# A change to a kernel

A Trainium2 kernel in raw Bass. Each change is traced through the code before it is run; then its result is given, and at the end why.

## The inputs

From the reference program:

~~~python
D_MODEL = 1024
BATCH = 1
SEQ = 512
DEPTH = 1
EPS = 1e-6
D_MIX = D_MODEL
GLA_HEADS = 4
GLA_DK = 64
GLA_DV = 128
GLA_WIDTH = GLA_HEADS * GLA_DV
GLA_QK_WIDTH = GLA_HEADS * GLA_DK
GLA_GATE_RANK = 16
GLA_GATE_NORMALIZER = 16.0
GLA_CHUNK = 64
SSD_HEADS = 8
SSD_HEAD_DIM = 64
SSD_WIDTH = SSD_HEADS * SSD_HEAD_DIM
SSD_GROUPS = 2
SSD_STATE = 64
SSD_CONV = 4
SSD_CHUNK = 128
SSD_BC_WIDTH = SSD_GROUPS * SSD_STATE
SSD_CONV_DIM = SSD_WIDTH + 2 * SSD_BC_WIDTH
IN_SIZES = (GLA_QK_WIDTH, GLA_QK_WIDTH, GLA_WIDTH, GLA_GATE_RANK, GLA_WIDTH,
            SSD_WIDTH, SSD_CONV_DIM, SSD_HEADS)
IN_TOTAL = (2 * GLA_QK_WIDTH + 2 * GLA_WIDTH + GLA_GATE_RANK
            + SSD_WIDTH + SSD_CONV_DIM + SSD_HEADS)
PEER_HEADS = 8
PEER_KEYS = 128
PEER_EXPERTS = PEER_KEYS * PEER_KEYS
PEER_TOPK = 16
PEER_DQ = 256
PEER_HALF = PEER_DQ // 2
PEER_BLOCK = 128
DEPTH_2 = 2
CHUNK = 64
N_A_LAYERS = DEPTH_2 // 2
N_B_LAYERS = DEPTH_2 - N_A_LAYERS
GMLP_BLOCK = 128
LN_EPS = 1e-5
def setup_inputs(seed=0):
    out = dict(first_inputs(seed))
    for name, value in second_inputs(seed + 1).items():
        if name != "x":
            out[name + "_2"] = value
    return out
def setup_inputs(seed=0):
    import zlib
    import numpy as np
    out = dict(_drawn_inputs(seed))
    spreads = {}
    factors = {'gla_norm_w': 3.313,
     'a_ln_b_2': 6.16,
     'ssd_conv_b': 3.333,
     'ssd_norm_w': 4.134,
     'norm_ffn_w': 3.382}
    for name, (base, spread) in spreads.items():
        noise = np.random.default_rng([zlib.crc32(name.encode()), seed]).standard_normal(out[name].shape)
        drawn = base * np.exp(spread * noise) if base else spread * noise
        out[name] = jnp.asarray(drawn.astype(out[name].dtype))
    for name, factor in factors.items():
        out[name] = (out[name] * factor).astype(out[name].dtype)
    return out
~~~

## The kernel

This version passes the check below. Parts that the changes do not touch are left out, as marked.

~~~python
import numpy as np
import concourse.bass as bass
from concourse import mybir
from contextlib import ExitStack
F32 = mybir.dt.float32
F32R = mybir.dt.float32r
I32 = mybir.dt.int32
U32 = mybir.dt.uint32
ALU = mybir.AluOpType
ACT = mybir.ActivationFunctionType
AX = mybir.AxisListType
T = 512
WR = 4
EPS = 1e-6
LN_EPS = 1e-5
NEG = -3.0e38
COLS = {}
_n = 0
for _name, _k in (("mix", 8), ("ffn", 8), ("fin", 8), ("g2", 64), ("kv", 8), ("glab", 2), ("glan", 1),
                  ("cw", 24), ("cb", 6), ("dskip", 4), ("ssdn", 4), ("dtb", 1), ("alog", 1)):
    COLS[_name] = _n
    _n += _k
NVEC = _n
class Lane:
    def __init__(self, sem):
        self.sem, self.count, self.items = sem, 0, []
    def put(self, fns, after, sem=None, by=1):
        if sem is None:
            self.count += 1
            token = (self.sem, self.count)
        else:
            token = None
        self.items.append((fns, after, sem or self.sem, by))
        return token
    def emit(self, eng):
        seen = {}
        for fns, after, sem, by in self.items:
            for s, v in after:
                if seen.get(s.name, 0) < v:
                    seen[s.name] = v
                    eng.wait_ge(s, v)
            for fn in fns[:-1]:
                fn(eng)
            last = fns[-1]
            if last is not None:
                last(eng).then_inc(sem, by)
class Ring:
    def __init__(self, bufs):
        self.bufs, self.free, self.at = bufs, [[] for _ in bufs], 0
    def take(self):
        i = self.at % len(self.bufs)
        self.at += 1
        return i, self.bufs[i], list(self.free[i])
    def release(self, i, *tokens):
        self.free[i] = list(tokens)
def build_program(nc, A, out):
    ctx = ExitStack()
    def sb(name, shape, dt=F32, scope=None):
        return (scope or ctx).enter_context(nc.sbuf_tensor(name, shape, dt))
    def sem(name):
        return ctx.enter_context(nc.semaphore(name))
    pe_l, act_l, dve_l, pool_l, sp_l = (Lane(sem(n)) for n in ("s_pe", "s_act", "s_dve", "s_pool", "s_sp"))
    def pe(fns, *after):
        return pe_l.put(fns if isinstance(fns, list) else [fns], after)
    def act(fn, *after):
        return act_l.put([fn], after)
    def dve(fn, *after):
        return dve_l.put([fn], after)
    after_part = []
    def pool(fn, *after):
        t = pool_l.put([fn], (*after, *after_part))
        after_part.clear()
        return t
    def pool_part(fn, *after):
        t = pool(fn, *after, (pool_l.sem, pool_l.count))
        after_part.append(t)
        return t
    dma_counts = {}
    def dma(dst, src, s, *after, lane=None):
        (lane or sp_l).put([lambda e: e.dma_start(dst, src)], after, sem=s, by=16)
        dma_counts[s.name] = dma_counts.get(s.name, 0) + 16
        return s, dma_counts[s.name]
    def lasts():
        return [(l.sem, l.count) for l in (pe_l, act_l, dve_l, pool_l) if l.count]
    gA = nc.dram_tensor("gA_scratch", (128, 128, T), F32, kind="Internal").ap()
    gG = nc.dram_tensor("gG_scratch", (128, 128, T), F32, kind="Internal").ap()
    hT = sb("hT", [128, 8, T])
    Xh = sb("Xh", [128, 8, T], F32R)
    Xl = sb("Xl", [128, 8, T], F32R)
    wraw = sb("wraw", [128, 4, 1024])
    wh = sb("wh", [128, WR, 1024], F32R)
    wl = sb("wl", [128, WR, 1024], F32R)
    tmpb = sb("tmpb", [128, 4, T])
    sqb = sb("sqb", [128, 2, T])
    sqacc = sb("sqacc", [128, T])
    rsb = sb("rsb", [128, 3, T])
    rst4 = sb("rst4", [128, 3, 4])
    stdb = sb("stdb", [128, T])
    ident = sb("ident", [128, 128])
    ones = sb("ones", [128, 128])
    iota = sb("iota", [128, 128])
    vec = sb("vec", [128, NVEC])
    ps = [ctx.enter_context(nc.psum_tensor(f"ps{i}", [128, T], F32)) for i in range(8)]
    def col(name, i=0, lo=0, hi=128):
        c = COLS[name] + i
        return vec[lo:hi, c:c + 1]
    tmp = Ring([tmpb[:, i, :] for i in range(4)])
    sq = Ring([sqb[:, i, :] for i in range(2)])
    banks = Ring(ps)
    s_in = sem("s_in")
    d_vec = dma(vec[:, :], A["vec"], s_in)
    c0 = pool(lambda e: e.memset(ident[:, :], 0.0))
    c_ident = pool(lambda e: e.affine_select(out=ident[:, :], in_=ident[:, :], compare_op=ALU.not_equal, fill=1.0,
                                             base=0, pattern=[[-1, 128]], channel_multiplier=1), c0)
# ... lines 115 to 127 left out
    def load_tile():
        n = state["dma"]
        if n < len(tiles):
            after = w_ready.get(n - 4, ())
            raw_ready[n] = dma(wraw[:, n % 4, :], tiles[n], wsem[n % 4], *after)
            state["dma"] += 1
    def split_tile():
        n = state["split"]
        if n >= len(tiles):
            return
        r, s = n % 4, n % WR
        free = w_used.get(n - WR, ())
        th = act(lambda e: e.activation(wh[:, s, :], wraw[:, r, :], ACT.Copy), raw_ready[n], *free)
        tl = pool(lambda e: e.tensor_tensor(wl[:, s, :], wraw[:, r, :], wh[:, s, :].bitcast(F32), ALU.subtract),
                  raw_ready[n], th, *free)
        w_ready[n] = (th, tl)
        state["split"] += 1
        load_tile()
    def next_tile():
        n = state["use"]
        state["use"] += 1
        return n, n % WR, w_ready[n]
    def tile_used(n, token):
        w_used[n] = (token,)
        split_tile()
    xt = A["xT"].rearrange("(c p) t -> p c t", p=128)
    htoks = []
    for i in range(4):
        if i == 1:
            load_tile()
            load_tile()
        htoks += [(dma(hT[:, 2 * i:2 * i + 2, :], xt[:, 2 * i:2 * i + 2, :], sem(f"s_x{i}")),)] * 2
    def three(o, ah, al, bh, bl, start, stop):
        return [lambda e: e.matmul(o, ah, bh, start=start, stop=False),
                lambda e: e.matmul(o, ah, bl, start=False, stop=False),
                lambda e: e.matmul(o, al, bh, start=False, stop=stop)]
    def linear(m_tiles, ready, evac, tiles_each=1, xh=None, xl=None, kcs=8, side=None, between=None, first=1, ring=None,
               late=None, warm=False):
        xh, xl, ring = xh or Xh, xl or Xl, ring or banks
        m, last, held = 0, None, []
        while m < m_tiles:
            group = first if m == 0 else 1
            if warm and m == m_tiles - 1:
                sqrt_next()
            bs = [ring.take() for _ in range(group)]
            for q in range(tiles_each):
                ws = [next_tile() for _ in range(group)]
                per = kcs // tiles_each
                for k in range(per):
                    kc = q * per + k
                    for (b, bank, free), (n, s, wtok) in zip(bs, ws):
                        last = pe(three(bank[:, :], wh[:, s, k * 128:(k + 1) * 128], wl[:, s, k * 128:(k + 1) * 128],
                                        xh[:, kc, :], xl[:, kc, :], kc == 0, kc == kcs - 1),
                                  *wtok, *free, *ready[kc])
                        if k == per - 1:
                            tile_used(n, last)
                    if between is not None:
                        between()
            held += [(m + i, b, bank, last) for i, (b, bank, free) in enumerate(bs)]
            m += group
            if late is not None and m < 4:
                continue
            if late is not None:
                late()
                late = None
            for i, b, bank, tok in held:
                ring.release(b, *evac(i, bank, tok))
                if side is not None:
                    side(i)
            held = []
        return last
    def linear_tok(ntiles, ready, evac, late=None):
        last = None
        for half in range(ntiles // 4):
            bs = [banks.take() for _ in range(4)]
            for q in range(4):
# ... lines 204 to 216 left out
        return last
    def split_x(c, src, tok, after, use_pool):
        th = act(lambda e: e.activation(Xh[:, c, :], src, ACT.Copy), tok, *after)
        eng = pool if use_pool else dve
        tl = eng(lambda e: e.tensor_tensor(Xl[:, c, :], src, Xh[:, c, :].bitcast(F32), ALU.subtract), th, tok, *after)
        return th, tl
    acc_free = []
    rs_used = [[], []]
    rs_count = [0]
    def sum_add(st, src, *toks):
        if not st:
            t = act(lambda e: e.activation(sqacc[:, :], src, ACT.Square), *toks, *acc_free)
            st.append(t)
            return t
        j, buf, free = sq.take()
        ts = act(lambda e: e.activation(buf, src, ACT.Square), *toks, *free)
        t = dve(lambda e: e.tensor_tensor(sqacc[:, :], sqacc[:, :], buf, ALU.add), ts, st[-1])
        sq.release(j, t)
        st.append(t)
        return ts
    def sum_done(st, scale, fixed=False, tokens=False):
        nonlocal acc_free
        i = 2 if fixed else rs_count[0] % 2
        used = [] if fixed else rs_used[i]
        rs = rsb[:, i, :]
        b, bank, free = banks.take()
# ... lines 243 to 261 left out
    RS, RS4, norm_tok = rsb[:, 2, :], rst4[:, 2, :], {}
    def stage_norm(st, tokens=False):
        def late():
            _, norm_tok["t"], _, norm_tok["t4"] = sum_done(st, 1.0 / 1024, fixed=True, tokens=tokens)
        return late
    def sqrt_next():
        act(lambda e: e.activation(warmb[:, :], epsc[:, :], ACT.Sqrt), c_eps)
    warmb = sb("warmb", [128, 1])
    epsc = sb("epsc", [128, 1])
    c_eps = pool(lambda e: e.memset(epsc[:, :], EPS))
    def fold(c, src, toks, w, i0, after):
        j, buf, free = tmp.take()
        t = dve(lambda e: e.tensor_scalar(buf, src[:, c, :], col(w, i0 + c), None, ALU.mult), d_vec, *toks, *free)
        r = split_x(c, buf, t, after, c > 0)
        tmp.release(j, *r)
        return r
    def norm_split(src, toks, w, i0, rs, tr, after):
        ready = []
        for c in range(8):
            j, buf, free = tmp.take()
            t = dve(lambda e, b=buf, c=c: e.scalar_tensor_tensor(out=b, in0=src[:, c, :], scalar=col(w, i0 + c),
                                                                 in1=rs, op0=ALU.mult, op1=ALU.mult),
                    tr, d_vec, *toks[c], *free)
            r = split_x(c, buf, t, after, c % 2 == 0)
            tmp.release(j, *r)
            ready.append(r)
        return ready
    def add_norm_fold(m, st, w, i0, htoks, after, w2=None, i2=0, tokens=False):
        rs, tr, _, _ = sum_done(st, 1.0 / 1024)
        new, ready = [], []
# ... lines 292 to 304 left out
    for _ in range(2):
        load_tile()
    ready, st = [], []
# ... lines 308 to 311 left out
    for _ in range(2):
# ... lines 313 to 335 left out
    misc_tok = []
    def scaled(dst, bank, tok, *after):
        return dve(lambda e: e.tensor_tensor(dst, bank[:, :], RS, ALU.mult), tok, norm_tok["t"], *after)
    def silu(dst, bank, tok):
        j, buf, free = tmp.take()
        t = scaled(buf, bank, tok, *free)
        t2 = act(lambda e: e.activation(dst, buf, ACT.Silu), t)
        tmp.release(j, t2)
        return t2, t
    def evac_in(m, bank, tok):
        if m == 0:
            misc_tok.append(scaled(misc[:, :], bank, tok))
            return misc_tok
        if m < 3:
            q_tok[m - 1] = scaled(qT[:, m - 1, :], bank, tok)
            return [q_tok[m - 1]]
        k_tok[m - 3] = scaled(kT[:, m - 3, :], bank, tok)
        return [k_tok[m - 3]]
# ... lines 354 to 373 left out
    linear(5, ready, evac_in, first=2, late=stage_norm(st, True))
    def evac_v(half, tc, bank, tok):
        v_tok[tc] = dve(lambda e: e.tensor_scalar(vt[:, tc, :], bank[:, :], RS4[:, tc:tc + 1], None, ALU.mult),
                        tok, norm_tok["t4"])
        return [v_tok[tc]]
# ... lines 379 to 465 left out
        def att_make(h):
            m, r = h // 2, 64 * (h % 2)
            b, bank, free = banks.take()
            t = pe([lambda e, c=c: e.matmul(bank[:, c * 128:(c + 1) * 128], kin[r:r + 64, m, c * 128:(c + 1) * 128],
                                            qT[r:r + 64, m, c * 128:(c + 1) * 128], start=True, stop=True)
                    for c in range(4)], kin_tok[m], qin_tok[m], *free)
            j, ab, af = attr.take()
            for c in range(4):
                cs = slice(c * 128, c * 128 + 128)
                t2 = dve(lambda e, cs=cs: e.copy_predicated(ab[:, cs], gmask[:, :], bank[:, cs]), t, t_gm, t_att0, *af)
            banks.release(b, t2)
            made[h] = (j, ab, t2)
# ... lines 478 to 527 left out
        cs = slice(c * 128, c * 128 + 128)
# ... lines 529 to 532 left out
    x_free = linear(14, ready, evac_rest, side=lambda m: next(steps, None))
    for _ in steps:
# ... lines 535 to 538 left out
    fence = lasts()
# ... lines 540 to 553 left out
    LT = sb("LT", [128, 4, T], scope=ssd)
# ... lines 555 to 560 left out
    b, bank, free = banks.take()
    fns = []
    for tc in range(4):
        for k, src in ((0, y), (1, acT)):
# ... lines 565 to 573 left out
        b, bank, free = banks.take()
# ... lines 575 to 585 left out
        b, bank, free = banks.take()
# ... lines 587 to 598 left out
        b, bank, free = banks.take()
# ... lines 600 to 605 left out
        b, bank, free = banks.take()
# ... lines 607 to 625 left out
        b, bank, free = banks.take()
# ... lines 627 to 669 left out
    def ssd_gate(m, t):
        obank = obs[m][1]
        t1 = dve(lambda e: e.scalar_tensor_tensor(out=xs[:, m, :], in0=xs[:, m, :], scalar=col("dskip", m),
                                                  in1=obank[:, :], op0=ALU.mult, op1=ALU.add), t)
        banks.release(obs[m][0], t1)
        yz_tok[m] = dve(lambda e: e.tensor_tensor(zs[:, m, :], zs[:, m, :], xs[:, m, :], ALU.mult), t1, z_tok[m])
    def ssd_norm(g):
        st = []
        for m in (2 * g, 2 * g + 1):
            sum_add(st, zs[:, m, :], yz_tok[m])
        rs, tr, _, _ = sum_done(st, 1.0 / 256)
        for m in (2 * g, 2 * g + 1):
            ja, ya, fa = tmp.take()
            t2 = dve(lambda e, m=m, ya=ya: e.scalar_tensor_tensor(
                out=ya, in0=zs[:, m, :], scalar=col("ssdn", m), in1=rs, op0=ALU.mult, op1=ALU.mult), tr, *fa)
            mix_ready[4 + m] = split_x(4 + m, ya, t2, [x_free], m % 2 == 0)
            tmp.release(ja, *mix_ready[4 + m])
# ... lines 687 to 697 left out
    fence = lasts()
# ... lines 699 to 702 left out
    def evac_add(m, bank, tok):
        new[m] = (dve(lambda e: e.tensor_tensor(hT[:, m, :], hT[:, m, :], bank[:, :], ALU.add), tok, *htoks[m]),)
        sum_add(st, hT[:, m, :], *new[m])
        return list(new[m])
    x_free = linear(8, [mix_ready[c] for c in range(8)], evac_add, first=2, warm=True)
    htoks = [new[m] for m in range(8)]
    rs, tr, _, _ = sum_done(st, 1.0 / 1024)
    ready = norm_split(hT, htoks, "ffn", 0, rs, tr, [x_free])
    peer = ExitStack()
    iT = sb("iT", [128, 3, T], scope=peer)
    gl = sb("gl", [128, 4, T], scope=peer)
    top = ExitStack()
    qb = sb("qb", [128, 2, T], scope=top)
    kb = sb("kb", [128, 16, 128], scope=top)
    sS = sb("sS", [128, 3, T], scope=top)
    sR = sb("sR", [128, 4, 128], scope=top)
    tv = sb("tv", [128, 4, 16, 16], scope=top)
    ti = sb("ti", [128, 4, 16, 16], U32, scope=top)
    tif = sb("tif", [128, 2, 16, 16], scope=top)
    cand = sb("cand", [128, 2, 256], scope=top)
    cand2 = sb("cand2", [128, 2, 256], scope=top)
    bs_ = sb("bs_", [128, 4, 8, 16], scope=top)
    bp = sb("bp", [128, 4, 8, 16], U32, scope=top)
    bab = sb("bab", [128, 2, 128], U32, scope=top)
    baf = sb("baf", [128, 2, 128], scope=top)
    oh16 = sb("oh16", [128, 2, 2048], scope=top)
    slot = sb("slot", [128, 2, 3, 128], scope=top)
    den = sb("den", [128, 8], scope=top)
    qbr = Ring([qb[:, i, :] for i in range(2)])
    ssr = Ring([sS[:, i, :] for i in range(3)])
    srr = Ring([sR[:, i, :] for i in range(4)])
    t_kb = dma(kb[:, :, :], A["keysT"].rearrange("m p k -> p m k"), sem("s_kb"), *fence)
    top_tok = {}
    pend = []
    def evac_q_late(m, bank, tok):
        i, qq, qf = qbr.take()
        t = act(lambda e: e.activation(qq, bank[:, :], ACT.Copy), tok, *qf, *fence)
        pend.append((m, i, qq, t))
        if len(pend) > 1:
            scores(*pend.pop(0))
        return [t]
    def scores(m, i, qq, t):
        b2, bank2, f2 = banks.take()
        t2 = pe([lambda e, tc=tc: e.matmul(bank2[:, tc * 128:(tc + 1) * 128], qq[:, tc * 128:(tc + 1) * 128], kb[:, m, :],
                                           start=True, stop=True) for tc in range(4)], t, t_kb, *f2)
        qbr.release(i, t2)
        js, ss, sf = ssr.take()
        t3 = act(lambda e: e.activation(ss, bank2[:, :], ACT.Copy), t2, *sf)
        banks.release(b2, t3)
        for tc in range(4):
            src = ss[:, tc * 128:(tc + 1) * 128]
            a8, b8 = tv[:, tc, m, 0:8], tv[:, tc, m, 8:16]
            ta = dve(lambda e, a8=a8, src=src: e.max(a8, src), t3, *fence)
# ... lines 756 to 763 left out
    linear(16, ready, evac_q_late, first=2)
    scores(*pend.pop(0))
    it_tok = {}
    tfr = {}
    def second_dve(tc):
        k2 = tc % 2
        prev = tfr.get(tc - 2, [])
        t_if = dve(lambda e: e.tensor_copy(tif[:, k2, :, :], ti[:, tc, :, :]), top_tok[15, tc], *prev)
        for h in range(8):
            c3 = cand[:, h % 2, :].rearrange("p (a b) -> p a b", b=16)
            cf, c2 = cand[:, h % 2, :], cand2[:, h % 2, :]
            a8, b8 = bs_[:, tc, h, 0:8], bs_[:, tc, h, 8:16]
            t = dve(lambda e, c3=c3, h=h: e.tensor_tensor(
                c3, tv[:, tc, 2 * h, :].unsqueeze(2).to_broadcast([128, 16, 16]),
                tv[:, tc, 2 * h + 1, :].unsqueeze(1).to_broadcast([128, 16, 16]), ALU.add), top_tok[15, tc])
            ta = dve(lambda e, a8=a8, cf=cf: e.max(a8, cf), t)
            dve(lambda e, a8=a8, cf=cf, h=h: e.max_index(bp[:, tc, h, 0:8], a8, cf), ta)
            tb = dve(lambda e, a8=a8, cf=cf, c2=c2: e.match_replace(c2, a8, cf, NEG), ta)
            tb = dve(lambda e, b8=b8, c2=c2: e.max(b8, c2), tb)
            tb = dve(lambda e, b8=b8, c2=c2, h=h: e.max_index(bp[:, tc, h, 8:16], b8, c2), tb)
        bflat = bp[:, tc, :, :].rearrange("p h k -> p (h k)")
        t1 = dve(lambda e: e.tensor_scalar(bab[:, 0, :], bflat, 4, None, ALU.logical_shift_right), tb)
        t2 = dve(lambda e: e.tensor_scalar(bab[:, 1, :], bflat, 15, None, ALU.bitwise_and), tb)
        t3 = dve(lambda e: e.tensor_copy(baf[:, :, :], bab[:, :, :]), t1, t2)
        for w in range(2):
            o4 = oh16[:, w, :].rearrange("p (h k a) -> p h k a", k=16, a=16)
            o3 = oh16[:, w, :].rearrange("p (s a) -> p s a", a=16)
            ta = dve(lambda e, o3=o3, w=w: e.tensor_tensor(
                o3, baf[:, w, :].unsqueeze(2).to_broadcast([128, 128, 16]),
                iota[:, 0:16].unsqueeze(1).to_broadcast([128, 128, 16]), ALU.is_equal), t3, c_iota)
            last = None
            tg = dve(lambda e, o4=o4, w=w: e.tensor_tensor(
                o4, o4, tif[:, k2, w:16:2, :].unsqueeze(2).to_broadcast([128, 8, 16, 16]), ALU.mult), ta, t_if)
            last = dve(lambda e, o3=o3, w=w: e.tensor_reduce(slot[:, k2, w, :], o3, AX.X, ALU.add), tg)
        b3 = bs_[:, tc, :, :]
        t = dve(lambda e: e.tensor_tensor(slot[:, k2, 2, :].rearrange("p (h k) -> p h k", k=16), b3,
                                          b3[:, :, 0:1].to_broadcast([128, 8, 16]), ALU.subtract), tb, *prev)
        tfr[tc] = [last]
        return t, last
    def second_exp(tc, t, last):
        k2 = tc % 2
        g = slot[:, k2, 2, :]
        g3 = g.rearrange("p (h k) -> p h k", k=16)
        t = act(lambda e: e.activation(g, g, ACT.Exp), t)
        t = dve(lambda e: e.tensor_reduce(den[:, :], g3, AX.X, ALU.add), t)
        t = dve(lambda e: e.reciprocal(den[:, :], den[:, :]), t)
        t = dve(lambda e: e.tensor_tensor(g3, g3, den[:, :].unsqueeze(2).to_broadcast([128, 8, 16]), ALU.mult), t)
        return t, last
    def second_transpose(tc, t, last):
        k2 = tc % 2
        b, bank, free = banks.take()
        t = pe([lambda e, w=w: e.transpose(bank[:, w * 128:(w + 1) * 128], slot[:, k2, w, :], ident[:, :])
                for w in range(3)], t, last, *free)
        t = act(lambda e: e.activation(iT[:, :, tc * 128:(tc + 1) * 128],
                                       bank[:, 0:384].rearrange("p (w t) -> p w t", w=3), ACT.Copy), t)
        banks.release(b, t)
        tfr[tc] = [t]
        it_tok[tc] = t
    gsc = {}
    def gate_setup():
        top_fence = lasts()
        top.close()
        gsc["s"] = ExitStack()
        gsc["gb"] = sb("gbuf", [128, 128, 128], scope=gsc["s"])
        oh = sb("oh", [128, 8, 2, 128], scope=gsc["s"])
        gsc["oh"] = Ring([oh[:, i, :, :] for i in range(8)])
        gsc["fence"] = top_fence
        gsc["store"] = []
        gsc["made"] = []
        gsc["sem"] = sem("s_g")
    def gate_make(tt):
        j, o, of = gsc["oh"].take()
        tc = tt // 128
        ta = dve(lambda e: e.tensor_scalar(o[:, 0, :], iota[:, :], iT[:, 0, tt:tt + 1], iT[:, 2, tt:tt + 1],
                                           ALU.is_equal, ALU.mult), it_tok[tc], *of, *gsc["fence"])
        tb = dve(lambda e: e.tensor_scalar(o[:, 1, :], iota[:, :], iT[:, 1, tt:tt + 1], None, ALU.is_equal),
                 it_tok[tc], *of)
        gsc["made"].append((tt, j, o, ta, tb))
    def gate_use():
        tt, j, o, ta, tb = gsc["made"].pop(0)
        gb, k, tl = gsc["gb"], tt % 4, tt % 128 - tt % 4
        if k == 0:
            gsc["bank"] = banks.take()
        b, bank, free = gsc["bank"]
        t = pe(lambda e: e.matmul(bank[:, k * 128:(k + 1) * 128], o[:, 0, :], o[:, 1, :], start=True, stop=True),
               ta, tb, *free)
        gsc["oh"].release(j, t)
        if k == 3:
            t = act(lambda e: e.activation(gb[:, :, tl:tl + 4].rearrange("p i t -> p t i"),
                                           bank[:, :].rearrange("p (t i) -> p t i", t=4), ACT.Copy),
                    t, *gsc["store"], *gsc["fence"])
            banks.release(b, t)
            gate_last["t"] = t
    s_ga = [sem(f"s_ga{i}") for i in range(4)]
    glr = Ring([gl[:, i, :] for i in range(4)])
    ga_store = {}
    gelu_pend = []
    def evac_u(m, bank, tok):
        i, g, gf = glr.take()
        t = act(lambda e: e.activation(g, bank[:, :], ACT.Gelu), tok, *gf, *fence)
        gelu_pend.append((m, i, g, t))
        if len(gelu_pend) > 1:
            store_u()
        return [t]
    def store_u():
        m, i, g, t = gelu_pend.pop(0)
        ga_store[m] = dma(gA[m, :, :], g, s_ga[i], t)
        glr.release(i, ga_store[m])
    plan = {}
    hold = {}
    for tc in range(4):
        plan.setdefault(6 + 7 * tc, []).append(("exp", tc))
        plan.setdefault(10 + 7 * tc, []).append(("tr", tc))
    for tc in range(4):
        for k in range(16):
            plan.setdefault(33 + 22 * tc + k, []).append(("gate", tc * 128 + k * 8))
        plan.setdefault(33 + 22 * tc + 16, []).append(("store", tc))
    for tc in range(4):
        hold[tc] = None
    gate_last = {}
    def side(m):
        for what, x in plan.get(m, ()):
            if what == "exp":
                hold[x] = second_exp(x, *second_dve(x))
            elif what == "tr":
                second_transpose(x, *hold[x])
                if x == 3:
                    gate_setup()
            elif what == "gate":
                for k in range(8):
                    gate_make(x + k)
            else:
                gv = gG.rearrange("b a t -> a b t")[:, :, x * 128:(x + 1) * 128]
                gsc["store"] = [dma(gv, gsc["gb"][:, :, :], gsc["sem"], gate_last["t"])]
        if m == 122:
            turn()
    s_la = [sem(f"s_la{i}") for i in range(4)]
    h_used, h_ready, l_free, l_ready, vst = {}, {}, {}, {}, {}
    def turn():
        vst["fence"] = lasts() + gsc["store"]
        gsc["s"].close()
        vst["scope"] = ExitStack()
        for name, n, dt in (("la", 4, F32), ("lg", 4, F32), ("Hh", 3, F32R), ("Hl", 3, F32R)):
            vst[name] = sb(name, [128, n, T], dt, scope=vst["scope"])
        for m in range(4):
            load_h(m)
        for m in range(3):
            make_h(m)
            load_h(m + 4)
    def load_h(m):
        i, la, lg = m % 4, vst["la"], vst["lg"]
        dma(la[:, i, :], gA[m, :, :], s_la[i], *l_free.get(m - 4, ()), *vst["fence"], ga_store[m])
        l_ready[m] = dma(lg[:, i, :], gG[m, :, :], s_la[i])
    def make_h(m):
        i, j = m % 4, m % 3
        la, lg, Hh, Hl = vst["la"], vst["lg"], vst["Hh"], vst["Hl"]
        t = dve(lambda e: e.tensor_tensor(la[:, i, :], la[:, i, :], lg[:, i, :], ALU.mult), l_ready[m])
        free = h_used.get(m - 3, ())
        th = act(lambda e: e.activation(Hh[:, j, :], la[:, i, :], ACT.Copy), t, *free)
        tl = dve(lambda e: e.tensor_tensor(Hl[:, j, :], la[:, i, :], Hh[:, j, :].bitcast(F32), ALU.subtract), th)
        h_ready[m] = (th, tl)
        l_free[m] = (th, tl)
    def between():
        if gsc.get("made"):
            gate_use()
    x_free = linear(128, ready, evac_u, side=side, between=between)
    while gelu_pend:
        store_u()
    acc = [banks.take() for _ in range(8)]
    Hh, Hl = vst["Hh"], vst["Hl"]
    def second(m, s, wtok, dc):
        cs = slice(dc * 128, dc * 128 + 128)
        return pe(three(acc[dc][1][:, :], wh[:, s, cs], wl[:, s, cs], Hh[:, m % 3, :], Hl[:, m % 3, :],
                        m == 0, m == 127), *wtok, *h_ready[m], *acc[dc][2])
    for m in range(125):
        n, s, wtok = next_tile()
        for dc in range(8):
            t = second(m, s, wtok, dc)
        h_used[m] = (t,)
        tile_used(n, t)
        make_h(m + 3)
        if m + 7 < 128:
            load_h(m + 7)
    sqrt_next()
    ws = [next_tile() for _ in range(3)]
    st = []
    for dc in range(8):
        for m, (n, s, wtok) in zip(range(125, 128), ws):
            t = second(m, s, wtok, dc)
            if dc == 7:
                tile_used(n, t)
        new[dc] = (dve(lambda e, dc=dc: e.tensor_tensor(hT[:, dc, :], hT[:, dc, :], acc[dc][1][:, :], ALU.add),
                       t, *htoks[dc]),)
        banks.release(acc[dc][0], *new[dc])
        sum_add(st, hT[:, dc, :], *new[dc])
    htoks = [new[m] for m in range(8)]
    fence = lasts()
    vst["scope"].close()
    peer.close()
    rs, tr, _, _ = sum_done(st, 1.0 / 1024)
    ready, st = [], []
    for c in range(8):
        t = dve(lambda e, c=c, rs=rs: e.scalar_tensor_tensor(out=hT[:, c, :], in0=hT[:, c, :], scalar=col("fin", c),
                                                             in1=rs, op0=ALU.mult, op1=ALU.mult), tr)
        new[c] = (t,)
        ready.append(fold(c, hT, new[c], "g2", 0, []))
    htoks = [new[c] for c in range(8)]
    for c in range(8):
# ... lines 972 to 984 left out
    v_toks, u_tok = {}, {}
    def evac_vn(half, tc, bank, tok):
        t = act(lambda e: e.activation(vn[:, tc, half * 512:(half + 1) * 512], bank[:, :], ACT.Gelu_apprx_tanh,
                                       scale=RS4[:, tc:tc + 1]), tok, norm_tok["t4"], *fence)
        v_toks[tc, half] = dve(lambda e: e.bn_stats(lnst[:, tc, half, :], vn[:, tc, half * 512:(half + 1) * 512]),
                               t, *fence)
        return [t]
    linear_tok(8, ready, evac_vn, late=stage_norm(st, True))
# ... lines 993 to 1005 left out
    def evac_u2(m, bank, tok):
        j, buf, free = tmp.take()
        t = dve(lambda e: e.tensor_tensor(buf, bank[:, :], RS, ALU.mult), tok, norm_tok["t"], *free)
        u_tok[m] = act(lambda e: e.activation(uT[:, m, :], buf, ACT.Gelu_apprx_tanh), t)
        tmp.release(j, u_tok[m])
        return [t]
    def gating(g):
        b, bank, free = banks.take()
        t = pe([lambda e, n=n: e.matmul(bank[:, n * 128:(n + 1) * 128], vn[:, n, g * 128:(g + 1) * 128],
                                        wsT[:, g, :], start=True, stop=True) for n in range(4)],
               *vtok.values(), t_ws, *free)
        t = dve(lambda e: e.tensor_tensor(
            mo[:, g, :].rearrange("p (n i) -> p n i", i=128), bank[:, :].rearrange("p (n i) -> p n i", i=128),
            lngb[:, 2, g * 128:(g + 1) * 128].unsqueeze(1).to_broadcast([128, 4, 128]), ALU.add), t, d_a)
        banks.release(b, t)
        gate_tok[g] = dve(lambda e: e.tensor_tensor(mo[:, g, :], mo[:, g, :], uT[:, g, :], ALU.mult), t, u_tok[g])
    def side_a(m):
        if m >= 2:
            gating(m - 2)
            if m == 7:
                gating(6)
    x_free = linear(8, ready, evac_u2, side=side_a)
    gating(7)
    ready = [split_x(g, mo[:, g, :], gate_tok[g], [x_free], g % 2 == 0) for g in range(8)]
    st = []
    def evac_mo(m, bank, tok):
        t = act(lambda e: e.activation(uT[:, m, :], bank[:, :], ACT.Copy), tok, gate_tok[m])
        return [t, sum_add(st, uT[:, m, :], t)]
    x_free = linear(8, ready, evac_mo, first=2, warm=True)
    htoks, ready, st = add_norm_fold(uT, st, "g2", 8, htoks, [x_free], "g2", 16)
    fence = lasts()
    ga.close()
    def ffn(layer, htoks, ready, st, fence, nxt, n0):
        late = stage_norm(st)
# ... lines 1040 to 1043 left out
        f_free, toks, st = [], {}, []
        for half in range(2):
            fr = {}
            def evac_up(m, bank, tok):
                j, b, free = tmp.take()
                t = act(lambda e: e.activation(b, bank[:, :], ACT.Relu), tok, *free)
                t2 = dve(lambda e: e.tensor_tensor(b, b, RS, ALU.mult), t, norm_tok["t"])
                t2 = dve(lambda e: e.tensor_tensor(b, b, b, ALU.mult), t2)
                th = dve(lambda e: e.tensor_copy(Fh[:, m, :], b), t2, *fence, *f_free)
                tl = dve(lambda e: e.tensor_tensor(Fl[:, m, :], b, Fh[:, m, :].bitcast(F32), ALU.subtract), th)
                tmp.release(j, tl)
                fr[m] = (th, tl)
                return [t]
            x_free = linear(16, ready, evac_up, first=2 - half, late=late if half == 0 else None)
            def evac_dn(m, bank, tok):
                if half == 0:
                    toks[m] = (act(lambda e: e.activation(fo[:, m, :], bank[:, :], ACT.Copy), tok, *fence),)
                else:
                    toks[m] = (dve(lambda e: e.tensor_tensor(fo[:, m, :], fo[:, m, :], bank[:, :], ALU.add),
                                   tok, *toks[m]),)
                    sum_add(st, fo[:, m, :], *toks[m])
                return list(toks[m])
            f_free = [linear(8, [fr[m] for m in range(16)], evac_dn, tiles_each=2, xh=Fh, xl=Fl, kcs=16,
                             warm=half == 1)]
        htoks, ready, st = add_norm_fold(fo, st, "g2", 32 * layer + 24, htoks, [x_free], nxt, n0)
        fence = lasts()
        sc.close()
        return htoks, ready, st, fence
    htoks, ready, st, fence = ffn(0, htoks, ready, st, fence, "kv", 0)
# ... lines 1073 to 1081 left out
    def evac_k(m, bank, tok):
        kt[m] = dve(lambda e: e.tensor_tensor(kTs[:, m, :], bank[:, :], RS, ALU.mult), tok, norm_tok["t"], *fence)
        return [kt[m]]
    linear(8, ready, evac_k, first=2, late=stage_norm(st, True))
    def evac_v2(half, tc, bank, tok):
        vtk[tc, half] = act(lambda e: e.activation(vs[:, tc, half * 512:(half + 1) * 512], bank[:, :], ACT.Copy,
                                                   scale=RS4[:, tc:tc + 1]), tok, norm_tok["t4"], *fence)
        return [vtk[tc, half]]
    x_free = linear_tok(8, ready, evac_v2)
    ready = [fold(c, hT, htoks[c], "g2", 32, [x_free]) for c in range(8)]
    def evac_q2(m, bank, tok):
        qt[m] = dve(lambda e: e.scalar_tensor_tensor(out=qTs[:, m, :], in0=bank[:, :], scalar=0.125, in1=RS,
                                                     op0=ALU.mult, op1=ALU.mult), tok, *fence)
        return [qt[m]]
    def part(*which):
        r = Ring([ps[i] for i in which])
        r.free = [banks.free[i] for i in which]
        return r
    sc_banks, tr_banks, o_banks, q_banks = part(0, 1, 2), part(3, 4), part(5), part(6, 7)
    s_b = [sem("s_b0"), sem("s_b1")]
    OFF = [0, 128, 384, 768]
    JOF = [0, 512, 896, 1152]
    bias_free = {}
    bias_tok = {}
    def load_bias(h):
        i = h % 2
        t = dma(bias[:, i, :], A["relb"][h, :, :], s_b[i], *bias_free.get(h - 2, ()), *fence)
        bias_tok[h] = pool_part(lambda e: e.memset(bias[0:64, i, 448:512], -1e30), t)
# ... lines 1110 to 1119 left out
        for I in range(4):
# ... lines 1121 to 1127 left out
        for I in range(4):
# ... lines 1129 to 1141 left out
    def att_exp(h):
        i, tn = h % 3, p_tok[h]
        for I in range(4):
            n = 128 * (I + 1)
            te = act(lambda e, n=n, I=I: e.activation(sc_[:, i, OFF[I]:OFF[I] + n], sc_[:, i, OFF[I]:OFF[I] + n],
                                                      ACT.Exp, bias=mx[:, i, 1, I:I + 1],
                                                      accum_out=mx[:, i, 2, I:I + 1]), tn)
        p_tok[h] = te
    def att_weights(h):
        i = h % 3
        tt = dve(lambda e: e.reciprocal(mx[:, i, 2, :], mx[:, i, 2, :]), p_tok[h])
        for I in range(4):
            n = 128 * (I + 1)
            p_tok[h] = dve(lambda e, n=n, I=I: e.tensor_scalar(
                sc_[:, i, OFF[I]:OFF[I] + n], sc_[:, i, OFF[I]:OFF[I] + n], mx[:, i, 2, I:I + 1], None, ALU.mult), tt)
    def att_step(h):
        i, ip, m, r = h % 3, h % 2, h // 2, 64 * (h % 2)
        free = h_free.get(h - 2, ())
        def trs(bank, o, J):
            return [lambda e, I=I: e.transpose(bank[:, o + (I - J) * 128:o + (I - J + 1) * 128],
                                               sc_[:, i, OFF[I] + J * 128:OFF[I] + (J + 1) * 128], ident[:, :])
                    for I in range(J, 4)]
# ... lines 1164 to 1193 left out
    def side_q(m):
        if m == 0:
            att_scores(0)
            att_exp(0)
            att_scores(1)
            att_exp(1)
            att_weights(0)
        else:
            att_step(2 * m - 2)
            att_step(2 * m - 1)
    x_free = linear(8, ready, evac_q2, side=side_q, ring=q_banks)
    ready = [split_x(c, qTs[:, c, :], at_tok[c], [x_free], True) for c in range(7)]
# ... lines 1206 to 1213 left out
    def evac_mo2(m, bank, tok):
        t = act(lambda e: e.activation(kTs[:, m, :], bank[:, :], ACT.Copy), tok, *after_att)
        return [t, sum_add(st, kTs[:, m, :], t)]
    x_free = linear(8, ready, evac_mo2, first=2, warm=True)
    htoks, ready, st = add_norm_fold(kTs, st, "g2", 40, htoks, [x_free], "g2", 48)
    fence = lasts()
    at.close()
    htoks, ready, st, fence = ffn(1, htoks, ready, st, fence, None, 0)
# ... lines 1222 to 1229 left out
        def body(eng, lane=lane):
            lane.emit(eng)
        reg(body)
    ctx.close()
def _tiles(w):
    k, m = w.shape
    return np.ascontiguousarray(w.reshape(k // 128, 128, m // 128, 128).transpose(2, 1, 0, 3)).reshape(
        -1, 128, k)
def _tiles_tok(w):
    k, m = w.shape
    return np.ascontiguousarray(w.reshape(4, 2, 128, m // 512, 512).transpose(3, 0, 2, 1, 4)).reshape(-1, 128, 1024)
def _up_down(up, down):
    u = _tiles(up).reshape(2, 16, 128, 1024)
    d = [_tiles(down[i * 2048:(i + 1) * 2048]).reshape(8, 128, 2, 1024).transpose(0, 2, 1, 3).reshape(16, 128, 1024)
         for i in range(2)]
    return u, d
def _layout(v):
# ... lines 1247 to 1249 left out
    at = np.cumsum([0, 256, 256, 512, 16, 512, 512, 768, 8])
    q, k, vv, gl, go, z, xbc, dt = (w[:, at[i]:at[i + 1]] for i in range(8))
    misc = np.zeros((1024, 128), np.float32)
    misc[:, 0:8] = dt
    misc[:, 32:48] = gl
    a["w_in"] = np.concatenate([_tiles(np.concatenate([misc, q, k], 1)), _tiles_tok(vv),
                                _tiles(np.concatenate([go, xbc, z], 1))], 0)
    a["w_out"] = _tiles(v["w_out"][0])
    a["w_q"] = _tiles(v["peer_w_query"][0])
    a["uT"] = np.ascontiguousarray(v["peer_u"][0].reshape(128, 128, 8, 128).transpose(1, 3, 2, 0)).reshape(
        128, 128, 1024)
    a["v"] = v["peer_v"][0]
    a["keysT"] = np.ascontiguousarray(v["peer_sub_keys"][0].reshape(16, 128, 128).transpose(0, 2, 1))
    a["w_gate2"] = v["gla_w_gate2"][0]
    wi = v["a_w_in_2"][0]
    a["a_in"] = np.concatenate([_tiles_tok(wi[:, 1024:]), _tiles(wi[:, :1024])], 0)
    a["a_out"] = _tiles(v["a_w_out_2"][0])
    for i in range(2):
        u, d = _up_down(v["w_up_2"][i], v["w_down_2"][i])
        a[f"up{i}"] = np.concatenate([u[0], d[0], u[1], d[1]], 0)
    a["w_k"] = _tiles(v["w_k_2"])
    a["w_v2"] = _tiles_tok(v["w_v_2"])
    a["w_q2"] = _tiles(v["b_w_q_2"][0])
    a["w_o2"] = _tiles(v["b_w_o_2"][0])
    a["wsT"] = np.ascontiguousarray(v["a_w_s_2"][0].transpose(2, 0, 1))
    rows = np.stack([v["a_ln_g_2"][0], v["a_ln_b_2"][0], v["a_b_s_2"][0].reshape(1024)], 0)
    a["rows"] = np.ascontiguousarray(np.broadcast_to(rows[None], (128, 3, 1024)))
    idx = np.clip(384 + np.arange(128)[:, None] - np.arange(512)[None, :], -256, 256) + 256
    a["relb"] = np.ascontiguousarray(v["b_rel_bias_2"][0][:, idx])
    def cols(x):
        return x.reshape(-1, 128).T
# ... lines 1281 to 1288 left out
def kernel(**inputs):
# ... lines 1290 to 1294 left out
    for name, a in laid.items():
        arrays[f"in_{name}"] = a
        aps[name] = nc.dram_tensor(f"in_{name}", a.shape, F32, kind="ExternalInput").ap()
    out = nc.dram_tensor("out_T", (1024, T), F32, kind="ExternalOutput").ap()
# ... lines 1299 to 1302 left out
~~~

## The check

Each version is built for the chip and then run in the instruction-level simulator with its race detector on. The run must end, and the outputs must be finite and agree with the reference within bounds. A version can fail by a data race, a semaphore race, a deadlock, NaN or inf, wrong values, a read of memory that it has not written, or a refusal by the build. The simulator fills memory that was never written with NaN and refuses most reads of bytes that still belong to an earlier tile.

## Change 1, to the kernel above

~~~diff
--- before.py
+++ after.py
@@ -11,6 +11,8 @@
 AX = mybir.AxisListType
 T = 512
 WR = 4
+SP = 64
+ND = T - SP
 EPS = 1e-6
 LN_EPS = 1e-5
 NEG = -3.0e38
@@ -82,8 +84,8 @@
         return s, dma_counts[s.name]
     def lasts():
         return [(l.sem, l.count) for l in (pe_l, act_l, dve_l, pool_l) if l.count]
-    gA = nc.dram_tensor("gA_scratch", (128, 128, T), F32, kind="Internal").ap()
-    gG = nc.dram_tensor("gG_scratch", (128, 128, T), F32, kind="Internal").ap()
+    gA = nc.dram_tensor("gA_scratch", (128, 128, ND), F32, kind="Internal").ap()
+    gG = nc.dram_tensor("gG_scratch", (128, 128, ND), F32, kind="Internal").ap()
     hT = sb("hT", [128, 8, T])
     Xh = sb("Xh", [128, 8, T], F32R)
     Xl = sb("Xl", [128, 8, T], F32R)
@@ -162,7 +164,7 @@
                 lambda e: e.matmul(o, ah, bl, start=False, stop=False),
                 lambda e: e.matmul(o, al, bh, start=False, stop=stop)]
     def linear(m_tiles, ready, evac, tiles_each=1, xh=None, xl=None, kcs=8, side=None, between=None, first=1, ring=None,
-               late=None, warm=False):
+               late=None, warm=False, t0=0):
         xh, xl, ring = xh or Xh, xl or Xl, ring or banks
         m, last, held = 0, None, []
         while m < m_tiles:
@@ -176,8 +178,9 @@
                 for k in range(per):
                     kc = q * per + k
                     for (b, bank, free), (n, s, wtok) in zip(bs, ws):
-                        last = pe(three(bank[:, :], wh[:, s, k * 128:(k + 1) * 128], wl[:, s, k * 128:(k + 1) * 128],
-                                        xh[:, kc, :], xl[:, kc, :], kc == 0, kc == kcs - 1),
+                        last = pe(three(bank[:, t0:T], wh[:, s, k * 128:(k + 1) * 128],
+                                        wl[:, s, k * 128:(k + 1) * 128], xh[:, kc, t0:T], xl[:, kc, t0:T],
+                                        kc == 0, kc == kcs - 1),
                                   *wtok, *free, *ready[kc])
                         if k == per - 1:
                             tile_used(n, last)
@@ -710,7 +713,11 @@
     ready = norm_split(hT, htoks, "ffn", 0, rs, tr, [x_free])
     peer = ExitStack()
     iT = sb("iT", [128, 3, T], scope=peer)
-    gl = sb("gl", [128, 4, T], scope=peer)
+    print("PEERALLOC", len([0]), pe_l.count)
+    gl = sb("gl", [128, 4, ND], scope=peer)
+    idx = sb("idx", [128, 64], U32, scope=peer)
+    gsp = sb("gsp", [128, 64], scope=peer)
+    hid = sb("hid", [128, 64], scope=peer)
     top = ExitStack()
     qb = sb("qb", [128, 2, T], scope=top)
     kb = sb("kb", [128, 16, 128], scope=top)
@@ -728,6 +735,8 @@
     oh16 = sb("oh16", [128, 2, 2048], scope=top)
     slot = sb("slot", [128, 2, 3, 128], scope=top)
     den = sb("den", [128, 8], scope=top)
+    ef = sb("ef", [64, 128], scope=top)
+    eu = sb("eu", [64, 128], U32, scope=top)
     qbr = Ring([qb[:, i, :] for i in range(2)])
     ssr = Ring([sS[:, i, :] for i in range(3)])
     srr = Ring([sR[:, i, :] for i in range(4)])
@@ -809,6 +818,17 @@
         t = dve(lambda e: e.reciprocal(den[:, :], den[:, :]), t)
         t = dve(lambda e: e.tensor_tensor(g3, g3, den[:, :].unsqueeze(2).to_broadcast([128, 8, 16]), ALU.mult), t)
         return t, last
+    sp_tok = {}
+    def sparse_index(t, last):
+        ta = dve(lambda e: e.scalar_tensor_tensor(out=ef[:, :], in0=slot[0:64, 0, 0, :], scalar=128.0,
+                                                  in1=slot[0:64, 0, 1, :], op0=ALU.mult, op1=ALU.add), last)
+        ta = dve(lambda e: e.tensor_copy(eu[:, :], ef[:, :]), ta)
+        s_i = sem("s_idx")
+        for s in range(2):
+            rows, cs = slice(64 * s, 64 * s + 64), slice(64 * s, 64 * s + 64)
+            dma(idx[rows, :], eu[:, cs], s_i, ta, *fence)
+            sp_tok["idx"] = dma(gsp[rows, :], slot[0:64, 0, 2, cs], s_i, t, *fence)
+        tfr[0] = [sp_tok["idx"]]
     def second_transpose(tc, t, last):
         k2 = tc % 2
         b, bank, free = banks.take()
@@ -817,7 +837,7 @@
         t = act(lambda e: e.activation(iT[:, :, tc * 128:(tc + 1) * 128],
                                        bank[:, 0:384].rearrange("p (w t) -> p w t", w=3), ACT.Copy), t)
         banks.release(b, t)
-        tfr[tc] = [t]
+        tfr[tc] = [t, *(tfr[0] if tc == 0 else [])]
         it_tok[tc] = t
     gsc = {}
     def gate_setup():
@@ -860,7 +880,7 @@
     gelu_pend = []
     def evac_u(m, bank, tok):
         i, g, gf = glr.take()
-        t = act(lambda e: e.activation(g, bank[:, :], ACT.Gelu), tok, *gf, *fence)
+        t = act(lambda e: e.activation(g, bank[:, SP:T], ACT.Gelu), tok, *gf, *fence)
         gelu_pend.append((m, i, g, t))
         if len(gelu_pend) > 1:
             store_u()
@@ -875,16 +895,66 @@
         plan.setdefault(6 + 7 * tc, []).append(("exp", tc))
         plan.setdefault(10 + 7 * tc, []).append(("tr", tc))
     for tc in range(4):
-        for k in range(16):
-            plan.setdefault(33 + 22 * tc + k, []).append(("gate", tc * 128 + k * 8))
-        plan.setdefault(33 + 22 * tc + 16, []).append(("store", tc))
+        at0, toks = (33, 47, 69, 91)[tc], range(max(SP, tc * 128), tc * 128 + 128, 8)
+        for k, x in enumerate(toks):
+            plan.setdefault(at0 + k, []).append(("gate", x))
+        plan.setdefault(at0 + len(toks), []).append(("store", tc))
+    plan.setdefault(34, []).append(("rows", 0))
+    plan.setdefault(36, []).append(("rows", 1))
     for tc in range(4):
         hold[tc] = None
     gate_last = {}
+    xrow = sqb[:, :, :].rearrange("p a t -> p (a t)")
+    fetch = [tmpb[:, 2 * i:2 * i + 2, :].rearrange("p a t -> p (a t)") for i in range(2)]
+    s_f = [sem("s_f0"), sem("s_f1")]
+    row, fetched = {}, {}
+    def gather(dst, src, k, s, *after):
+        col_k = idx[:, k:k + 1]
+        pool_l.put([lambda e: e.indirect_dma_start(out=dst, out_offset=None, in_=src,
+                                                   in_offset=bass.IndirectOffsetOnAxis(ap=col_k, axis=0))],
+                   (sp_tok["idx"], *after), sem=s, by=16)
+        dma_counts[s.name] = dma_counts.get(s.name, 0) + 16
+        return s, dma_counts[s.name]
+    print("ROWDEF", pe_l.count)
+    def row_sums():
+        row["tmp"] = [tmp.take() for _ in range(4)]
+        row["sq"] = [sq.take() for _ in range(2)]
+        free = [x for q in row["tmp"] + row["sq"] for x in q[2]]
+        x3 = fetch[0].rearrange("p (c t) -> p c t", t=128)
+        for s in range(2):
+            row["sum"] = dve(lambda e, s=s: e.tensor_tensor(
+                x3[:, :, 64 * s:64 * s + 64], Xh[:, :, 0:SP].bitcast(F32), Xl[:, :, 0:SP].bitcast(F32), ALU.add),
+                *free, *[t for r in ready for t in r])
+    def row_transposes():
+        x3 = fetch[0].rearrange("p (c t) -> p c t", t=128)
+        for half in range(2):
+            b, bank, free = banks.take()
+            t = pe([lambda e, c=c: e.transpose(bank[:, c * 128:(c + 1) * 128], x3[:, 4 * half + c, :], ident[:, :])
+                    for c in range(4)], row["sum"], *free)
+            row["x"] = act(lambda e: e.activation(xrow[:, half * 512:(half + 1) * 512], bank[:, :], ACT.Copy),
+                           t, row["sum"])
+            banks.release(b, row["x"])
+        row["t"] = t
+        print("ROWT", pe_l.count)
+        for k in range(2):
+            fetched[k] = gather(fetch[k], A["un"], k, s_f[k], row["t"])
+    def row_dot(k):
+        g = fetch[k % 2]
+        row[k] = dve(lambda e: e.tensor_tensor_reduce(out=g, in0=g, in1=xrow, scale=1.0, scalar=0.0, op0=ALU.mult,
+                                                      op1=ALU.add, accum_out=hid[:, k:k + 1]), fetched[k], row["x"])
+        if k > 0 and k + 1 < 64:
+            fetched[k + 1] = gather(fetch[(k + 1) % 2], A["un"], k + 1, s_f[(k + 1) % 2], row[k - 1])
+        if k == 63:
+            for q in row["tmp"]:
+                tmp.release(q[0], row[k], row[k - 1])
+            for q in row["sq"]:
+                sq.release(q[0], row[k])
     def side(m):
         for what, x in plan.get(m, ()):
             if what == "exp":
                 hold[x] = second_exp(x, *second_dve(x))
+                if x == 0:
+                    sparse_index(*hold[x])
             elif what == "tr":
                 second_transpose(x, *hold[x])
                 if x == 3:
@@ -892,9 +962,14 @@
             elif what == "gate":
                 for k in range(8):
                     gate_make(x + k)
+            elif what == "rows":
+                (row_sums, row_transposes)[x]()
             else:
-                gv = gG.rearrange("b a t -> a b t")[:, :, x * 128:(x + 1) * 128]
-                gsc["store"] = [dma(gv, gsc["gb"][:, :, :], gsc["sem"], gate_last["t"])]
+                lo = max(SP, x * 128)
+                gv = gG.rearrange("b a t -> a b t")[:, :, lo - SP:(x + 1) * 128 - SP]
+                gsc["store"] = [dma(gv, gsc["gb"][:, :, lo - x * 128:128], gsc["sem"], gate_last["t"])]
+        if 40 <= m < 104:
+            row_dot(m - 40)
         if m == 122:
             turn()
     s_la = [sem(f"s_la{i}") for i in range(4)]
@@ -904,7 +979,10 @@
         gsc["s"].close()
         vst["scope"] = ExitStack()
         for name, n, dt in (("la", 4, F32), ("lg", 4, F32), ("Hh", 3, F32R), ("Hl", 3, F32R)):
-            vst[name] = sb(name, [128, n, T], dt, scope=vst["scope"])
+            vst[name] = sb(name, [128, n, ND], dt, scope=vst["scope"])
+        vst["vg"] = sb("vg", [128, 3, 1024], scope=vst["scope"])
+        vst["va"] = sb("va", [128, 1024], scope=vst["scope"])
+        vst["fold"] = sb("foldI", [128, 64], scope=vst["scope"])
         for m in range(4):
             load_h(m)
         for m in range(3):
@@ -926,16 +1004,41 @@
     def between():
         if gsc.get("made"):
             gate_use()
-    x_free = linear(128, ready, evac_u, side=side, between=between)
+    x_free = linear(128, ready, evac_u, side=side, between=between, t0=SP)
     while gelu_pend:
         store_u()
     acc = [banks.take() for _ in range(8)]
     Hh, Hl = vst["Hh"], vst["Hl"]
     def second(m, s, wtok, dc):
         cs = slice(dc * 128, dc * 128 + 128)
-        return pe(three(acc[dc][1][:, :], wh[:, s, cs], wl[:, s, cs], Hh[:, m % 3, :], Hl[:, m % 3, :],
+        return pe(three(acc[dc][1][:, SP:T], wh[:, s, cs], wl[:, s, cs], Hh[:, m % 3, :], Hl[:, m % 3, :],
                         m == 0, m == 127), *wtok, *h_ready[m], *acc[dc][2])
+    vg, va, foldI = vst["vg"], vst["va"], vst["fold"]
+    s_vg = [sem(f"s_vg{i}") for i in range(3)]
+    t = act(lambda e: e.activation(hid[:, :], hid[:, :], ACT.Gelu), row[63])
+    t_hid = dve(lambda e: e.tensor_tensor(hid[:, :], hid[:, :], gsp[:, :], ALU.mult), t, sp_tok["idx"])
+    t_fold = dve(lambda e: e.tensor_tensor(foldI[:, :], ident[:, 0:64], ident[:, 64:128], ALU.add),
+                 c_ident, *vst["fence"])
+    vsum, vgot = {}, {}
+    def v_get(k):
+        if k < 64:
+            vgot[k] = gather(vg[:, k % 3, :], A["v"], k, s_vg[k % 3], *vst["fence"],
+                             *([vsum[k - 3]] if k >= 3 else []))
+    def v_add(k):
+        if k == 0:
+            vsum[k] = dve(lambda e: e.tensor_scalar(va[:, :], vg[:, 0, :], hid[:, 0:1], None, ALU.mult),
+                          vgot[0], t_hid)
+        else:
+            vsum[k] = dve(lambda e: e.scalar_tensor_tensor(out=va[:, :], in0=vg[:, k % 3, :], scalar=hid[:, k:k + 1],
+                                                           in1=va[:, :], op0=ALU.mult, op1=ALU.add),
+                          vgot[k], vsum[k - 1])
+    v_get(0)
+    v_get(1)
     for m in range(125):
+        if m % 3 != 2 and 6 <= m < 6 + 96:
+            k = (m - 6) // 3 * 2 + (m - 6) % 3
+            v_get(k + 2)
+            v_add(k)
         n, s, wtok = next_tile()
         for dc in range(8):
             t = second(m, s, wtok, dc)
@@ -952,6 +1055,8 @@
             t = second(m, s, wtok, dc)
             if dc == 7:
                 tile_used(n, t)
+        t = pe(lambda e, dc=dc: e.matmul(acc[dc][1][:, 0:SP], va[:, dc * 128:(dc + 1) * 128], foldI[:, :],
+                                         start=True, stop=True), vsum[63], t_fold)
         new[dc] = (dve(lambda e, dc=dc: e.tensor_tensor(hT[:, dc, :], hT[:, dc, :], acc[dc][1][:, :], ALU.add),
                        t, *htoks[dc]),)
         banks.release(acc[dc][0], *new[dc])
@@ -1259,6 +1364,7 @@
     a["uT"] = np.ascontiguousarray(v["peer_u"][0].reshape(128, 128, 8, 128).transpose(1, 3, 2, 0)).reshape(
         128, 128, 1024)
     a["v"] = v["peer_v"][0]
+    a["un"] = v["peer_u"][0]
     a["keysT"] = np.ascontiguousarray(v["peer_sub_keys"][0].reshape(16, 128, 128).transpose(0, 2, 1))
     a["w_gate2"] = v["gla_w_gate2"][0]
     wi = v["a_w_in_2"][0]
~~~

### Trace

1. The diff in order.
- `SP = 64` and `ND = 448` are added. `gA` and `gG` shrink to width 448.
- `linear` gains `t0`, which slices banks, `xh` and `xl` to `t0:T`.
- `gl` becomes [128,4,448]. `idx`, `gsp` and `hid` join the peer scope; `ef` and `eu` join the top scope. Prints are added.
- `sparse_index` adds four DMAs on `s_idx`. `tfr[0]` keeps their token.
- `evac_u` reads `bank[:, SP:T]`. The gate plan drops tokens 0 to 63, and rows steps appear at m=34 and m=36.
- `row_sums`, `row_transposes`, `gather` and `row_dot` use `tmpb`, `sqb`, two banks, `s_f0` and `s_f1`.
- `turn` shrinks four buffers and adds `vg`, `va` and `foldI`. `v_get` and `v_add` use `s_vg0..2`. A last matmul fills `acc[dc][:, 0:64]`. `un` is a new input.

2. Space. Always-live bytes per partition: six 16384-byte buffers = 98304, `tmpb` 8192, `sqb` 4096, `sqacc` 2048, `rsb` 6144, `rst4` 48, `stdb` 2048, three constants 1536, `vec` 139*4 = 556, and `warmb` and `epsc` 8. The sum is 122980. Peer: 6144 + 7168 + 768 = 14080. Gate scope: 65536 + 8192 = 73728. The total is 210788, against about 208 KiB = 212992. Before the change peer took 14336, so this peak falls by 256. Top scope is about 60 KiB, and the turn scope is 25088 + 12288 + 4096 + 256. Both are below the gate peak. Unseen small buffers were there before and do not grow.

3. `linear` with t0=64. The bank, `xh` and `xl` operands are 448 wide, bank columns 64..511 are written, and `evac_u` reads exactly those into a 448-wide `g`. Shapes agree with `gA[m, :, :]`. Columns 0..63 are not read by it.

4. `sparse_index`. Does a partial count satisfy a waiter? Four DMAs bring `s_idx` to 64, and `sp_tok["idx"]` is overwritten up to (s_idx, 64). Only the total is waited for, so all four have landed. Is `slot[.., 0, ..]` reused too early? `tfr[0]` carries that token into `second_dve(2)` through `prev`, and the later `lasts()` fence then covers the reads of `eu` too, because DVE has passed that wait.

5. Gate plan. tc=0 has tokens 64, 72, .., 120: eight entries at m=33..40, store at 41. tc=1 runs 47..62, store at 63. tc=3 runs 91..106, store at 107. `gate_setup` is at m=31, before all of these. The tc=0 store sends `gb[:, :, 64:128]` to `gG` columns 0..63, and both are 64 wide.

6. `row_sums` at m=34. It takes all four `tmp` and both `sq` buffers, and waits for their frees and for every `ready` token. `x3` is [128,8,128], and each of two writes fills 64 token columns. Neither side step nor `evac_u` uses `tmp`, so the buffers stay owned until `row_dot(63)` at m=103 releases them.

7. `row_transposes` at m=36. `Lane.put` only stores functions; `emit` calls them in `body`, long after the Python loop has ended. Which names are bound at creation? The lambda is `lambda e, c=c: e.transpose(bank[:, c * 128:(c + 1) * 128], x3[:, 4 * half + c, :], ident[:, :])`. Only `c` is a default. `bank` and `half` are locals of `row_transposes`, reassigned by the loop. The ACT lambda `xrow[:, half * 512:(half + 1) * 512], bank[:, :]` binds neither. Elsewhere, `norm_split` writes `b=buf, c=c`, and `three(...)` receives its values as arguments.

8. At emission, then, `half` is 1 and `bank` is the second bank, called B2, in all ten instructions:
- PE group 1: waits `row["sum"]` and the free of B1; writes B2 columns 0..511 from chunks 4..7.
- ACT copy 1: waits group 1; reads B2, writes `xrow[:, 512:1024]`.
- PE group 2: waits `row["sum"]` and B2's free list at the take, which is the earlier user's token; writes B2 again.
- ACT copy 2: waits group 2; reads B2, writes the same half of `xrow`.

9. Does anything hold PE group 2 until ACT copy 1 has read B2? Its waits name DVE's sum and an older token. `banks.release(b, row["x"])` in trip 0 attaches copy 1 to B1's ring slot, so B2's list does not carry it. PE runs group 2 straight after group 1, which is exactly when the increment lets ACT start. These are a TensorE write and a ScalarE read of all 128 partitions of one bank, unordered and overlapping in time. The Trainium skill's PSUM page calls this pair on one bank and quadrant a collision, which is not arbitrated.

10. Is the older user of B2 covered for group 1? Counting takes from m=34 (one linear, two gate banks per m), B1 reuses the first gate bank of m=34 and B2 the second. Group 1 waits for the first gate copy only. The last weight wait, for tile 36, names a split put before evac 32, so it does not cover the second gate copy. That is another unordered pair, though probably far apart in time.

11. Values. `xrow[:, 0:512]` is `sqb[:, 0, :]` and receives no write here. It keeps old finite squares, so `row_dot` sums half of each dot product against them. `hid` would be wrong even without the race.

12. The remaining places. Gathers alternate `s_f0` and `s_f1`, and `fetched[k+1]` waits `row[k-1]`, so one DMA per semaphore is in flight. In the second phase k=0 falls at m=6 and k=63 at m=100. `v_get(k+2)` waits `vsum[k-1]`, the last reader of its third of `vg`. The final matmul into columns 0..63 comes after the accumulation group on PE, so its start flag clears bits that nothing needs, and `foldI` adds partitions s and s+64. No cycle appears: each wait names an item put earlier.

13. Weighing. The late-bound `bank` puts both transpose groups and both copies on one bank without an order between copy 1 and group 2. That is met in the simulation at m=36, before the wrong values can be compared with the reference at the end. No build refusal was found. The forecast is a data race on that PSUM bank, with wrong values next in rank.

Verdict before the run: it fails with a data race (chance of passing: 3 in 100).

### Result

The version failed with a data race.

~~~text
PsumBankConflict: PSUM bank conflict (core 0): Activation READ(ps5) and the earlier PE WRITE(ps5) both use PSUM bank 5, partitions 0-31, and nothing orders them: the earlier instruction is PE instruction #2326 and engine Activation is only synchronized with PE instructions through #2322.
Prior Instruction I-16007 :  PE Matmult out=[dt.float32@ps5_set+384:[[512, 128], [1, 128]]] in=[dt.float32@ident_set:[[128, 128], [1, 128]], dt.float32@tmpb_set+896:[[2048, 128], [1, 128]]] start_tensor_calc=True stop_tensor_calc=True is_transpose=True tile_size=(128, 128) tile_position=(0, 0)  update:S[s_pe]++1
Current Instruction I-5763 : ACT Activation wait:S[s_dve]>=888 out=[dt.float32@sqb_set+512:[[1024, 128], [1, 512]]] in=[dt.float32@ps5_set:[[512, 128], [1, 512]], 0, 1, 0] func=ActivationFunctionType.Copy  update:S[s_act]++1
~~~

## Trying a fix

Steps 7 to 9 found this fault: Activation I-5763 is copy 1, synchronized through PE #2322, the end of group 1; PE #2326 closes group 2 on the same `ps5`. Both lambdas must bind `bank` and `half` per trip, which also mends `xrow`.

~~~diff
--- before.py
+++ after.py
@@ -930,7 +930,9 @@
         for half in range(2):
             b, bank, free = banks.take()
-            t = pe([lambda e, c=c: e.transpose(bank[:, c * 128:(c + 1) * 128], x3[:, 4 * half + c, :], ident[:, :])
+            t = pe([lambda e, c=c, bank=bank, half=half: e.transpose(bank[:, c * 128:(c + 1) * 128],
+                                                                     x3[:, 4 * half + c, :], ident[:, :])
                     for c in range(4)], row["sum"], *free)
-            row["x"] = act(lambda e: e.activation(xrow[:, half * 512:(half + 1) * 512], bank[:, :], ACT.Copy),
+            row["x"] = act(lambda e, bank=bank, half=half: e.activation(xrow[:, half * 512:(half + 1) * 512],
+                                                                        bank[:, :], ACT.Copy),
                            t, row["sum"])
             banks.release(b, row["x"])
~~~

Each trip now writes and reads its own bank, and its waits and release name that bank. Group 2 no longer touches what copy 1 reads, and both halves of `xrow` are filled. No buffer, semaphore or wait is added. The risk lies after m=36, where the first run never reached: the gathers, `row_dot`, the second phase and the final fold matmul. Their printed waits and indices agree, so a pass is likely, with some doubt left for values and build-independent simulator rules. Chance of passing: 82 in 100.

The patched version passed the check.

The pass confirms that binding `bank` and `half` in both lambdas cures the fault; the patched version was not run on a chip. The edits to the two lambdas ran together, so neither is proven alone. The patch adds no wait and gives up no part of the change. The gathers, the dot products of `row_dot`, the weighted sums of `v_add` and the fold matmul also passed. The printed code shows no other place to mend.

## Why change 1 failed

The deciding rule is Python's late binding, in the code: a stored lambda reads a free name when `emit` calls it, while its tokens were computed per trip. Before the change, `norm_split` bound its loop names as defaults and `three` took them as arguments. The Trainium skill's PSUM page adds that two engines on one bank and quadrant must be ordered; on a chip a collision is an error and returns wrong read data.

The trace in hindsight. The forecast was right, by the real cause. Steps 7 to 9 decided it.

Step 10 is false: "That is another unordered pair". The second gate bank of m=36 is the bank that the linear of m=34 used. Its matmuls wait for `evac_u` of m=34 on `s_act`, put after both gate copies of m=34. PE passes that wait before group 1, so B2's old user is covered.

The wrong values of step 11 were never compared, because the race ended the first run. The same defaults remove them from the patched version, whose outputs agreed with the reference.

To carry over. When a change adds a loop that stores lambdas to be called later, check that every loop-varying name in them, the buffer included and not only the inner index, is bound at creation, and compare the buffer really used with the one whose tokens are waited for.
